# A change to a kernel

A Trainium2 kernel in raw Bass. Each change is traced through the code before it is run; then its result is given, and at the end why.

## The inputs

From the reference program:

~~~python
D_MODEL = 1024
BATCH = 1
SEQ = 1024
DEPTH = 1
CHUNK = 64
Q_BLOCK = 128
A_HEADS = 8
A_HEAD_DIM = 64
B_Q_HEADS = 16
B_KV_HEADS = 2
B_GROUP = B_Q_HEADS // B_KV_HEADS
B_HEAD_DIM = 64
WINDOW = 128
WINDOW_CHUNKS = WINDOW // CHUNK
NUM_BUCKETS = 32
MAX_DISTANCE = 128
TOTAL_HEADS = A_HEADS + B_Q_HEADS
D_FF = 4 * D_MODEL
DEEPNORM_ALPHA = (2 * DEPTH) ** 0.25
DEEPNORM_BETA = (8 * DEPTH) ** -0.25
LN_EPS = 1e-5
NEG_INF = -1e30
A_QK_WIDTH = A_HEADS * 2 * A_HEAD_DIM
A_V_WIDTH = A_HEADS * 2 * A_HEAD_DIM
B_Q_WIDTH = B_Q_HEADS * B_HEAD_DIM
B_KV_WIDTH = B_KV_HEADS * B_HEAD_DIM
IN_WIDTH = 2 * A_QK_WIDTH + A_V_WIDTH + B_Q_WIDTH + 2 * B_KV_WIDTH + 2 * D_MODEL
kernel_name = 'hybrid_diffattn_swa_sink_gated_deepnorm'
_drawn_inputs = setup_inputs
def setup_inputs(seed: int = 0) -> dict:
    key = jax.random.key(seed)
    ks = jax.random.split(key, 24)
    nrm = jax.random.normal
    f_in = D_MODEL ** -0.5
    col_scale = jnp.concatenate([
        jnp.ones((2 * A_QK_WIDTH,)), jnp.full((A_V_WIDTH,), DEEPNORM_BETA),
        jnp.ones((B_Q_WIDTH + B_KV_WIDTH,)), jnp.full((B_KV_WIDTH,), DEEPNORM_BETA),
        jnp.ones((2 * D_MODEL,))]) * f_in
    return {
        'x': nrm(ks[0], (BATCH, SEQ, D_MODEL)),
        'ln_in_g': 1.0 + 0.02 * nrm(ks[1], (D_MODEL,)),
        'ln_in_b': 0.02 * nrm(ks[2], (D_MODEL,)),
        'rel_bias': 0.5 * nrm(ks[3], (NUM_BUCKETS, TOTAL_HEADS)),
        'w_in': nrm(ks[4], (DEPTH, D_MODEL, IN_WIDTH)) * col_scale,
        'lambda_q1': 0.1 * nrm(ks[5], (DEPTH, A_HEAD_DIM)),
        'lambda_k1': 0.1 * nrm(ks[6], (DEPTH, A_HEAD_DIM)),
        'lambda_q2': 0.1 * nrm(ks[7], (DEPTH, A_HEAD_DIM)),
        'lambda_k2': 0.1 * nrm(ks[8], (DEPTH, A_HEAD_DIM)),
        'subln_g': 1.0 + 0.02 * nrm(ks[9], (DEPTH, 2 * A_HEAD_DIM)),
        'sinks': 0.5 * nrm(ks[10], (DEPTH, B_Q_HEADS)),
        'w_branch_a': nrm(ks[11], (DEPTH, A_V_WIDTH, D_MODEL)) * (DEEPNORM_BETA * A_V_WIDTH ** -0.5),
        'w_branch_b': nrm(ks[12], (DEPTH, B_Q_WIDTH, D_MODEL)) * (DEEPNORM_BETA * B_Q_WIDTH ** -0.5),
        'w_out': nrm(ks[13], (DEPTH, D_MODEL, D_MODEL)) * (DEEPNORM_BETA * f_in),
        'ln1_g': 1.0 + 0.02 * nrm(ks[14], (DEPTH, D_MODEL)),
        'ln1_b': 0.02 * nrm(ks[15], (DEPTH, D_MODEL)),
        'w_ff1': nrm(ks[16], (DEPTH, D_MODEL, D_FF)) * (DEEPNORM_BETA * f_in),
        'w_ff2': nrm(ks[17], (DEPTH, D_FF, D_MODEL)) * (DEEPNORM_BETA * D_FF ** -0.5),
        'ln2_g': 1.0 + 0.02 * nrm(ks[18], (DEPTH, D_MODEL)),
        'ln2_b': 0.02 * nrm(ks[19], (DEPTH, D_MODEL)),
    }
def setup_inputs(seed=0):
    import zlib
    import numpy as np
    out = dict(_drawn_inputs(seed))
    spreads = {}
    factors = {'lambda_q1': 200.0,
     'lambda_k1': 5.041,
     'lambda_q2': 7.362,
     'lambda_k2': 8.0,
     'subln_g': 26.971,
     'sinks': 200.0,
     'w_branch_b': 14.882,
     'ln1_g': 7.881,
     'ln1_b': 7.885,
     'ln2_g': 24.738,
     'ln2_b': 24.024}
    for name, (base, spread) in spreads.items():
        noise = np.random.default_rng([zlib.crc32(name.encode()), seed]).standard_normal(out[name].shape)
        drawn = base * np.exp(spread * noise) if base else spread * noise
        out[name] = __import__('jax').numpy.asarray(drawn.astype(out[name].dtype))
    for name, factor in factors.items():
        out[name] = (out[name] * factor).astype(out[name].dtype)
    return out
~~~

## The kernel

This version passes the check below. Parts that the changes do not touch are left out, as marked.

~~~python
import math
from contextlib import ExitStack
import numpy as np
import concourse.bass as bass
from concourse import mybir
F32 = mybir.dt.float32
F32R = mybir.dt.float32r
ALU = mybir.AluOpType
ACT = mybir.ActivationFunctionType
P = 128
SEQ = 1024
DM = 1024
KT = DM // P
NT = SEQ // P
HALF = 512
CHUNK = 64
HD = 64
# ... lines 18 to 30 left out
Q_A, K_A, V_A, Q_B, K_B, V_B, G_A, G_B = 0, 1024, 2048, 3072, 4096, 4224, 4352, 5376
TILES = ([(k, h) for h in range(A_HEADS) for k in ("qa", "ka", "va")]
         + [("kb", 0), ("vb", 0)] + [("qb", j) for j in range(B_PAIRS)]
         + [(kind, c) for kind in ("gb", "mb", "ga", "ma") for c in range(KT)]
         + [("ff", n) for n in range(2 * FF_STEPS)])
TILE = {t: n for n, t in enumerate(TILES)}
FF0 = TILE[("ff", 0)]
# ... lines 38 to 45 stand in the diff
        ORDER += [(_n, 0), (_n + 1, 0), (_n, 1), (_n + 1, 1)]
POS = {o: g for g, o in enumerate(ORDER)}
LAST = [max(POS[(_n, 0)], POS[(_n, 1)]) for _n in range(len(TILES))]
B_GROUP = POS[(TILE[("qb", 0)], 1)]
def freed(kind_by_act, group):
    return sum((TILES[ORDER[g][0]][0] in FREED_BY_ACT) == kind_by_act for g in range(group + 1))
def count_of(kinds, group):
# ... lines 53 to 60 stand in the diff
            if _h > 0:
                BATCHES += [("pa", _h - 1, NT - 1, b) for b in range(2)]
            BATCHES += [("va", _h, b) for b in range(2)]
        else:
            BATCHES += [("pa", _h, _i - 1, b) for b in range(1 + (_i - 1) // 4)]
BATCHES += [("pa", A_HEADS - 1, NT - 1, b) for b in range(2)]
BATCHES += [("vb", 0, b) for b in range(2)]
BATCHES += [("pb", s, b) for s in range(B_STEPS) for b in range(2 if s % NT else 1)]
BATCHES += [(kind, t, b) for kind in ("ya", "h1") for t in range(NT) for b in range(2)]
BATCH = {b: n for n, b in enumerate(BATCHES)}
# ... lines 71 to 74 left out
def program(nc, x, ln_in_g, ln_in_b, rel_bias, w_in, lambda_q1, lambda_k1, lambda_q2, lambda_k2, subln_g, sinks,
            w_branch_a, w_branch_b, w_out, ln1_g, ln1_b, w_ff1, w_ff2, ln2_g, ln2_b, bucket_onehot, identity, out):
    h_spill = nc.dram_tensor("h_spill", (SEQ, DM), F32, kind="Internal").ap()
# ... lines 78 to 81 left out
    with ExitStack() as ctx:
        def sb(name, shape, dt=F32):
            return ctx.enter_context(nc.sbuf_tensor(name, shape, dt))
        def sem(name):
            return ctx.enter_context(nc.semaphore(name))
        y_at = -(-nc.sbuf_base // 32) * 32
        y = [sb("y_hi", [P, KT, SEQ], F32R), sb("y_lo", [P, KT, SEQ], F32R)]
        aux = [nc.alloc_sbuf_tensor_at(f"aux{i}", [P, 2, SEQ], F32, offset=y_at + (i * KT + 6) * SEQ * 4) for i in range(2)]
        hT = [sb("hT_hi", [P, KT, SEQ], F32R), sb("hT_lo", [P, KT, SEQ], F32R)]
        res = sb("res", [P, NT, DM])
        mix = sb("mix", [P, 4, SEQ])
        w_raw = sb("w_raw", [P, KT, P])
        w = [sb("w_hi", [P, 2, KT, P], F32R), sb("w_lo", [P, 2, KT, P], F32R)]
        o_buf = sb("o_buf", [P, DM])
        bias_b_buf = sb("bias_b_buf", [P, DM])
        bias_b = [t[:, 0:768].rearrange("p (j m k) -> p j m k", j=2, m=2) for t in (bias_b_buf, o_buf)]
        ident = sb("ident", [P, P])
        small = sb("small", [P, 260])
# ... lines 100 to 108 left out
        s_b = mix[:, 0:2, :].rearrange("p s k -> p (s k)")[:, 0:1568].rearrange("p (s c k) -> p s c k", s=2, c=4)
        p_b = mix[:, 2:4, 0:768]
        o_sum = o_buf[:, 0:512].rearrange("p (s e) -> p s e", s=2)
        o_rows = o_buf[:, 512:1024].rearrange("p (s e) -> p s e", s=4)
# ... lines 113 to 119 stand in the diff
        lam_rows = mix[:, 3, 600:600 + 4 * HD].rearrange("p (n d) -> p n d", n=4)
        ln_late = [o_buf[:, :], bias_b_buf[:, :]]
        u = [t[:, 0:4, :].rearrange("p (s n) q -> p s n q", n=2) for t in y]
        w2 = [t[:, 4:8, :].rearrange("p (s n) c -> p s n c", n=2) for t in y]
        w2_raw = mix[:, 0:2, :]
        u_full = mix[:, 2:4, :]
        eps = small[:, 0:1]
        neg_lam = small[:, 1:2]
        sub_g = small[:, 2:3]
        lam_e = small[:, 4:8]
        sink = small[:, 8:24]
        mean_var = small[:, 240:248]
        rstd = small[:, 252:256]
        stats = small[:, 30:42]
        mx = small[:, 42:50].rearrange("p (s m c) -> p s m c", s=2, m=2)
        neg_max = small[:, 50:54].rearrange("p (s m) -> p s m", s=2)
        sums = small[:, 54:58].rearrange("p (s m) -> p s m", s=2)
        inv = small[:, 58:62].rearrange("p (s m) -> p s m", s=2)
        coef = small[:, 62:64]
        neg_mean = small[:, 248:252]
        sink_b, neg_sink = (small[:, 160 + 16 * n:176 + 16 * n].rearrange("p (g c) -> p g c", c=4) for n in range(2))
        mx4, neg_max4, sums4, inv4 = (small[:, 192 + 8 * n:200 + 8 * n].rearrange("p (s c) -> p s c", s=2) for n in range(4))
        sq_sum = small[:, 72:136].rearrange("p (t h) -> p t h", h=A_HEADS)
        std = small[:, 256:260]
        banks = [ctx.enter_context(nc.psum_tensor(f"bank{i}", [P, HALF], F32)) for i in range(8)]
        GEMM, SC, TR, PV = banks[0:2], banks[2:5], banks[5:7], banks[7]
# ... lines 146 to 151 stand in the diff
        w_hi_done = sem("w_hi_done")
        w_lo_done = sem("w_lo_done")
        gemm_done = sem("gemm_done")
        freed_act = sem("freed_act")
# ... lines 156 to 159 left out
        tr_lo = sem("tr_lo")
# ... lines 161 to 176 left out
        std_done = sem("std_done")
        var_ready = sem("var_ready")
        ln_centred = sem("ln_centred")
        ln_gain = sem("ln_gain")
        ln_done = sem("ln_done")
        spilled = sem("spilled")
        line_done = sem("line_done")
        line_sb_done = sem("line_sb_done")
# ... lines 185 to 221 left out
        def w_source(kind, n):
            cols = {"qa": Q_A, "ka": K_A, "va": V_A, "kb": K_B, "vb": V_B, "ga": G_A, "gb": G_B}
# ... lines 224 to 238 left out
            return [(w_raw[:, g * 4:g * 4 + 4, :], src[:, g * 4:g * 4 + 4, :]) for g in range(2)]
        def row(a):
            a = a if len(a.shape) == 1 else a[0]
            return a.partition_broadcast(P)
        def probs_tiles(batch):
# ... lines 244 to 246 left out
                return [(n, s_a[:, i % 2, 0, (4 * b + n) * P:(4 * b + n + 1) * P]) for n in range(min(4, i + 1 - 4 * b))]
            if kind == "pb":
                _, s, b = batch
# ... lines 250 to 256 stand in the diff
            return [(n, src[:, (4 * batch[2] + n) * P:(4 * batch[2] + n + 1) * P]) for n in range(4)]
        def batch_views(batch, part):
            kind, n = batch[0], BATCH[batch]
            bank = TR[n % 2][:, :].rearrange("p (n q) -> p n q", q=P)
# ... lines 261 to 264 left out
            if kind == "pb":
                _, s, b = batch
                width = 512 if b == 0 else 256
                return [(pT_b[s % 2][part][:, 512 * b:512 * b + width], TR[n % 2][:, 0:width])]
            if kind == "va":
                b = batch[2]
                return [(v_a[:, 4 * b:4 * b + 4, part, :], bank[:, :, :])]
            if kind == "vb":
                tiles = slice(4 * batch[2], 4 * batch[2] + 4)
# ... lines 274 to 280 stand in the diff
            def load_weights(n):
                if n >= 1:
                    sp.wait_ge(w_lo_done, n)
                for dst, src in w_source(*TILES[n]):
                    sp.dma_start(dst, src).then_inc(raw_loaded, 16)
# ... lines 286 to 309 stand in the diff
                if h >= 2:
                    sp.wait_ge(scores_read, SCORE[("a", h - 1, 0, 0, 0)])
                sp.dma_start(bias_a[:, h % 2, SEQ - 2 * P:SEQ], skewed(h, -P, 2 * P)).then_inc(bias_loaded[h % 2], 16)
            def load_residual(t):
                sp.wait_ge(merged_lo, 2 * (t + 1))
                sp.dma_start(res[:, t, :], h_spill[t * P:(t + 1) * P, :]).then_inc(res_loaded[t], 16)
# ... lines 316 to 325 left out
            for n in range(2, FF0):
                kind, i = TILES[n]
                load_weights(n)
# ... lines 329 to 340 stand in the diff
                if kind == "qb" and i in (2, 4, 6):
                    load_bias_b(i // 2)
                if n >= 3 and TILES[n - 3][0] == "mb":
                    c = TILES[n - 3][1]
                    sp.wait_ge(freed_dve, freed(False, 2 * (n - 3) + 1))
                    sp.dma_start(mix_spill[c], mix[:, c % 4, :]).then_inc(mix_stored[c % 4], 16)
# ... lines 347 to 349 left out
                    sp.dma_start(res[:, c, :], o_spill[c * P:(c + 1) * P, :]).then_inc(o_loaded[c], 16)
                if kind == "ga" and i >= 4:
                    sp.wait_ge(mix_stored[i - 4], 32)
                    sp.dma_start(mix[:, i - 4, :], mix_spill[i - 4]).then_inc(mix_loaded[i - 4], 16)
                if n >= 3 and TILES[n - 3][0] == "ma" and TILES[n - 3][1] < 4:
                    c = TILES[n - 3][1]
                    sp.wait_ge(mixed, 2 * (c + 1))
                    sp.dma_start(mix[:, c, :], mix_spill[c + 4]).then_inc(mix_loaded[c], 16)
                if kind == "ma" and i == KT - 1:
                    load_weights(n + 1)
                    for t in range(NT):
# ... lines 361 to 364 left out
                        sp.dma_start(mix[:, t % 4, :], w_out[0, t * P:(t + 1) * P, :]).then_inc(wo_loaded[t], 16)
# ... lines 366 to 371 left out
                    sp.dma_start(ln_late[0], row(ln1_g)).then_inc(late_loaded, 16)
                    sp.dma_start(ln_late[1], row(ln1_b)).then_inc(late_loaded, 16)
            ff1 = w_ff1[0].rearrange("(t p) c -> p t c", p=P)
            ff2 = w_ff2[0].rearrange("(n p) c -> p n c", p=P)
            def load_step(s, tiles=2):
# ... lines 377 to 379 left out
                for n in range(tiles):
                    sp.wait_ge(w_lo_done, s * 2 + (FF0 + n + 1))
                    for g in range(2):
                        sp.dma_start(w_raw[:, g * 4:g * 4 + 4, :], ff1[:, g * 4:g * 4 + 4, bass.ds(col[n], P)]).then_inc(raw_loaded, 16)
# ... lines 384 to 394 left out
            for t in range(NT):
                sp.wait_ge(ln_done, 2 * NT + t + 1)
                sp.dma_start(out[0, t * P:(t + 1) * P, :], res[:, t, :]).then_inc(stored, 16)
            sp.wait_ge(stored, 16 * NT)
            sp.wait_ge(spilled, 16 * NT)
# ... lines 400 to 403 left out
        def _(pe):
# ... lines 405 to 408 left out
            def group(n, half, kts=range(KT)):
                g = POS[(n, half)]
                if kts[0] == 0:
                    pe.wait_ge(w_lo_done, n + 1)
                    if g >= 2:
                        act = TILES[ORDER[g - 2][0]][0] in FREED_BY_ACT
                        pe.wait_ge(freed_act if act else freed_dve, freed(act, g - 2))
                right = y if TILES[n][0] in ("ma", "mb") else hT
                for t in kts:
                    mm = three(GEMM[g % 2][:, :], [a[:, n % 2, t, :] for a in w],
                               [a[:, t, half * HALF:(half + 1) * HALF] for a in right], t == 0, t == KT - 1)
                if kts[-1] == KT - 1:
                    mm.then_inc(gemm_done, 1)
            def transposes(batch):
                n = BATCH[batch]
                if n >= 2:
                    pe.wait_ge(tr_lo, n - 1)
                for at, src in probs_tiles(batch):
                    mm = pe.transpose(TR[n % 2][:, at * P:(at + 1) * P], src, ident[:, :])
                mm.then_inc(tr_done, 1)
            def scores(units, k_slot, pieces):
                if units[1] >= 3:
                    pe.wait_ge(scores_read, units[1] - 2)
                for queries, keys, at in pieces:
                    for left, right in ((0, 0), (0, 1), (1, 0)):
                        for m in range(2):
                            rows = slice(m * HD, (m + 1) * HD)
                            mm = pe.matmul(SC[units[m] % 3][:, at:at + keys.stop - keys.start], queries[left][rows],
                                           k[right][rows, k_slot, keys], start=not (left or right), stop=left == 1)
                            if left == 1 and at == pieces[-1][2]:
# ... lines 439 to 458 stand in the diff
                if n:
                    pe.wait_ge(pv_read, n)
                for t in range(i + 1):
                    pe.matmul(PV[:, 0:2 * P], pT[0][:, t, :], v_a[:, t, :, :], start=t == 0, stop=False)
                    mm = pe.matmul(PV[:, 0:P], pT[1][:, t, :], v_a[:, t, 0, :], start=False, stop=t == i)
                mm.then_inc(pv_done, 1)
            for h in range(A_HEADS):
                at = 0
                for i in range(NT):
# ... lines 468 to 485 left out
                    if i == 0:
                        pe.wait_ge(freed_act, freed(True, LAST[TILE[("va", h)]]))
# ... lines 488 to 508 left out
            def attend_b(s):
# ... lines 510 to 519 left out
                for n, v in enumerate(values):
                    mm = three(PV[:, 0:2 * P], v, [t[:, n * 2 * P:(n + 1) * 2 * P] for t in pT_b[s % 2]], n == 0, n == len(values) - 1)
# ... lines 522 to 548 left out
            for n in range(KT):
                pe.wait_ge(merged_lo, 2 * n + 2)
                pe.wait_ge(*wo_split(n))
                for g in range(4):
                    t, half = g // 2, g % 2
                    mm = three(RING[g][:, :], [a[:, n, t * P:(t + 1) * P] for a in hT],
# ... lines 555 to 562 left out
            for t in range(2, NT):
                for half in range(2):
                    pe.wait_ge(ring_read, ring - 3)
                    for n in range(KT):
                        mm = three(RING[ring % 4][:, :], [a[:, n, t * P:(t + 1) * P] for a in hT],
# ... lines 568 to 573 left out
            def hidden(s, n, half):
                pe.wait_ge(w_lo_done, s * 2 + (FF0 + n + 1))
                pe.wait_ge(freed_dve, s * 4 + (MLP_FREED + 2 * n + half - 1))
                for t in range(KT):
                    mm = three(GEMM[half][:, :], [a[:, n, t, :] for a in w],
                               [a[:, t, half * HALF:(half + 1) * HALF] for a in hT], t == 0, t == KT - 1)
                mm.then_inc(gemm_done, 1)
            def result(s, slot):
                pe.wait_ge(u_lo, s * 4)
                pe.wait_ge(w2_lo, s)
                for g in range(2 * NT):
                    t, half = g // 2, g % 2
                    pe.wait_ge(ring_read, s * 2 * NT + (g - 3))
                    for n in range(2):
                        mm = three(RING[g % 4][:, :], [a[:, slot, n, t * P:(t + 1) * P] for a in u],
                                   [a[:, slot, n, half * HALF:(half + 1) * HALF] for a in w2], n == 0, n == 1)
                    mm.then_inc(ring_done, 1)
            for n in range(2):
                for half in range(2):
# ... lines 593 to 596 left out
                    if n == 0:
                        pe.wait_ge(tr_lo, BATCH[("h1", 4 * half + 3, 1)] + 1)
# ... lines 599 to 610 left out
        def _(act):
            splits = [0]
            def split_weights(upto):
                while splits[0] <= min(upto, len(TILES) - 1):
                    n = splits[0]
                    act.wait_ge(raw_loaded, 32 * (n + 1))
                    if n >= 2:
                        act.wait_ge(gemm_done, LAST[n - 2] + 1)
                    act.activation(w[0][:, n % 2], w_raw[:, :, :], ACT.Copy).then_inc(w_hi_done, 1)
                    splits[0] += 1
            def batch_hi(batch, scale=1.0):
                act.wait_ge(tr_done, BATCH[batch] + 1)
                for dst, src in batch_views(batch, 0):
                    ins = act.activation(dst, src, ACT.Copy, scale=scale)
                ins.then_inc(tr_hi, 1)
            def group_hi(n, half):
                kind, h = TILES[n]
                g = POS[(n, half)]
                act.wait_ge(gemm_done, g + 1)
                cols = slice(half * HALF, (half + 1) * HALF)
                src = GEMM[g % 2][:, :]
                if kind == "qa":
                    act.activation(q[0][:, h % 2, cols], src, ACT.Copy, scale=SCALE).then_inc(qk_hi, 1)
                elif kind == "qb":
                    act.activation(q_b[0][:, half, h % 2, :], src, ACT.Copy, scale=SCALE).then_inc(qk_hi, 1)
                elif kind in ("ka", "kb"):
                    act.activation(k[0][:, h % 2, cols], src, ACT.Copy).then_inc(qk_hi, 1)
                elif kind in ("va", "vb"):
                    act.activation(vT[:, cols], src, ACT.Copy).then_inc(freed_act, 1)
                else:
                    act.activation(res[:, h, cols], src, ACT.Sigmoid).then_inc(freed_act, 1)
# ... lines 642 to 679 stand in the diff
                act.dma_start(o_spill[i * P:(i + 1) * P, h * P:(h + 1) * P], o_rows[:, n % 4, :]).then_inc(o_stored[n % 4], 16)
            def out_rows(n, h, i):
                act.wait_ge(pv_read, n + 1)
                act.wait_ge(inv_ready, n + 1)
                if n >= 4:
                    act.wait_ge(o_stored[n % 4], 16 * (n // 4))
                act.activation(o_rows[:, n % 4, :], o_sum[:, n % 2, 0:P], ACT.Copy, scale=inv[:, i % 2, 0:1]).then_inc(o_scaled, 1)
                if n >= 1:
                    act.wait_ge(sq_done, n)
                act.activation(unused[:, :], o_sum[:, n % 2, 0:P], ACT.Square, scale=inv[:, i % 2, 0:1],
# ... lines 690 to 694 left out
            for h in range(A_HEADS):
                at = 0
                for i in range(NT):
# ... lines 698 to 702 left out
                    for m in range(2):
                        e = act.activation(s_a[:, i % 2, m, 0:(i + 1) * P], s_a[:, i % 2, m, 0:(i + 1) * P], ACT.Exp,
                                           bias=neg_max[:, i % 2, m:m + 1], accum_out=sums[:, i % 2, m:m + 1])
# ... lines 706 to 732 left out
            for s in range(B_STEPS):
# ... lines 734 to 736 left out
                for c in range(4):
                    e = act.activation(s_b[:, slot, c, first:193], s_b[:, slot, c, first:193], ACT.Exp,
                                       bias=neg_max4[:, slot, c:c + 1], accum_out=sums4[:, slot, c:c + 1])
# ... lines 740 to 756 left out
            for kind in ("b", "a"):
# ... lines 758 to 771 left out
                for c in range(KT):
                    split_weights(TILE[("m" + kind, c)] + 1)
                    if kind == "a":
                        for half in range(2):
# ... lines 776 to 779 left out
                            cols = slice(half * HALF, (half + 1) * HALF)
# ... lines 781 to 790 left out
            def act_step(s, slot, split=(0, 1)):
                for n in range(2):
                    if n in split:
                        act.wait_ge(gemm_done, s * 4 + 2 * (FF0 + n))
                        act.wait_ge(raw_loaded, s * 64 + 32 * (FF0 + n + 2))
                        act.activation(w[0][:, 1 - n], w_raw[:, :, :], ACT.Copy).then_inc(w_hi_done, 1)
                    if n == 0:
                        act.wait_ge(ring_done, max(s, 1) * 2 * NT if isinstance(s, int) else s * 2 * NT)
                        act.wait_ge(w2_loaded, s * 16 + 16)
                        act.activation(w2[0][:, slot], w2_raw, ACT.Copy).then_inc(w2_hi, 1)
                    for half in range(2):
                        act.wait_ge(u_full_done, s * 4 + (2 * n + half + 1))
                        cols = slice(half * HALF, (half + 1) * HALF)
                        act.activation(u[0][:, slot, n, cols], u_full[:, n, cols], ACT.Copy).then_inc(u_hi, 1)
# ... lines 805 to 814 left out
        def _(pool):
            splits = [0]
            def split_weights(upto):
                while splits[0] <= min(upto, len(TILES) - 1):
                    n = splits[0]
                    pool.wait_ge(w_hi_done, n + 1)
                    pool.tensor_tensor(w[1][:, n % 2], w_raw[:, :, :], w[0][:, n % 2].bitcast(F32), ALU.subtract).then_inc(w_lo_done, 1)
                    splits[0] += 1
            def gain(g, t):
                pool.tensor_tensor(res[:, t, :], res[:, t, :], g, ALU.mult).then_inc(ln_gain, 1)
            def bias_a_rest(h):
                slot = h % 2
# ... lines 827 to 841 stand in the diff
            pool.wait_ge(scores_read, SCORE[("b", 0, 0, 0, 0)])
            for part in range(2):
                pool.memset(v_side[part].bitcast(F32), 0.0).then_inc(v_zero, 1)
            pool.wait_ge(pv_done, A_HEADS * NT)
# ... lines 846 to 852 left out
            for s in range(B_STEPS):
# ... lines 854 to 860 left out
                pool.tensor_tensor(p_b[:, slot, 0:HALF].rearrange("p (c k) -> p c k", c=4), s_b[:, slot, :, CHUNK:192],
                                   inv4[:, slot, :].unsqueeze(2).broadcast_to([P, 4, P]), ALU.mult).then_inc(pb_scaled, 1)
# ... lines 863 to 868 left out
            for n in WO_POOL:
                pool.wait_ge(wo_hi, n + 1)
                pool.tensor_tensor(y[1][:, n, :], mix[:, n % 4, :], y[0][:, n, :].bitcast(F32), ALU.subtract).then_inc(wo_lo[0], 1)
            def pool_step(s, slot, split=(0, 1)):
                for n in range(2):
                    if n in split:
                        pool.wait_ge(w_hi_done, s * 2 + (FF0 + n + 2))
                        pool.tensor_tensor(w[1][:, 1 - n], w_raw[:, :, :], w[0][:, 1 - n].bitcast(F32), ALU.subtract).then_inc(w_lo_done, 1)
                    if n == 0:
                        pool.wait_ge(w2_hi, s + 1)
                        pool.tensor_tensor(w2[1][:, slot], w2_raw, w2[0][:, slot].bitcast(F32), ALU.subtract).then_inc(w2_lo, 1)
                    for half in range(2):
                        pool.wait_ge(u_hi, s * 4 + (2 * n + half + 1))
                        cols = slice(half * HALF, (half + 1) * HALF)
                        pool.tensor_tensor(u[1][:, slot, n, cols], u_full[:, n, cols], u[0][:, slot, n, cols].bitcast(F32),
                                           ALU.subtract).then_inc(u_lo, 1)
# ... lines 885 to 892 left out
            for t in range(NT):
                pool.wait_ge(std_done, 2 * NT + t + 1)
                gain(ln_late[0], t)
        @block.vector
        def _(dve):
            ticks = [0]
            def link(ins):
                ticks[0] += 1
                ins.then_inc(dve_chain, 1)
                dve.wait_ge(dve_chain, ticks[0])
            def batch_lo(batch, scale=None):
                dve.wait_ge(tr_hi, BATCH[batch] + 1)
                for (dst, src), (hi, _) in zip(batch_views(batch, 1), batch_views(batch, 0)):
                    if scale is None:
                        ins = dve.tensor_tensor(dst, src, hi.bitcast(F32), ALU.subtract)
                    else:
                        ins = dve.scalar_tensor_tensor(dst, src, scale, hi.bitcast(F32), ALU.mult, ALU.subtract)
                ins.then_inc(tr_lo, 1)
            def qk_lo(n, half):
                kind, h = TILES[n]
                g = POS[(n, half)]
                dve.wait_ge(qk_hi, count_of(("qa", "ka", "kb", "qb"), g))
                cols = slice(half * HALF, (half + 1) * HALF)
                if kind == "qb":
                    hi, lo = (t[:, half, h % 2, :] for t in q_b)
                else:
                    hi, lo = (t[:, h % 2, cols] for t in (q if kind == "qa" else k))
                dve.scalar_tensor_tensor(lo, GEMM[g % 2][:, :], 1.0 if kind in ("ka", "kb") else SCALE, hi.bitcast(F32), ALU.mult, ALU.subtract).then_inc(freed_dve, 1)
            def moments(n, t):
                s = n % 4
                for half in range(2):
                    ins = dve.bn_stats(stats[:, 6 * half:6 * half + 6], res[:, t, half * HALF:(half + 1) * HALF])
# ... lines 925 to 930 stand in the diff
                    dve.wait_ge(var_ready, n + 1)
                    dve.scalar_tensor_tensor(res[:, t, :], res[:, t, :], neg_mean[:, s:s + 1], ln_late[0], ALU.add, ALU.mult).then_inc(ln_gain, 1)
                dve.wait_ge(std_done, n + 1)
# ... lines 934 to 953 stand in the diff
            link(ins)
            for m in range(2):
                ins = dve.reduce_sum(lam_e[:, m:m + 1], lam_rows[:, 2 * m, :], mybir.AxisListType.X)
            ins.then_inc(lam_dve, 1)
            dve.tensor_scalar(sub_g, sub_g, 1.0 - LAMBDA_INIT, None, ALU.mult)
            dve.tensor_copy(sink_b.rearrange("p g (j m) -> p g j m", m=2), sink.rearrange("p (m g j) -> p g j m", m=2, j=2))
            dve.tensor_scalar(neg_sink.rearrange("p g (j m) -> p g j m", m=2), sink.rearrange("p (m g j) -> p g j m", m=2, j=2), -1.0, None, ALU.mult)
            dve.wait_ge(lam_act, 1)
# ... lines 962 to 969 stand in the diff
                    dve.wait_ge(o_scaled, n - 1)
                if 2 <= n < A_HEADS * NT + 2:
                    dve.wait_ge(sq_done, min(n - 1, A_HEADS * NT))
                dve.tensor_reduce(o_sum[:, n % 2, 0:P], PV[:, 0:2 * P].rearrange("p (r e) -> p e r", r=2),
                                  mybir.AxisListType.X, ALU.add).then_inc(pv_read, 1)
            for h in range(A_HEADS):
                at = 0
                dve.wait_ge(bias_ready, h + 1)
                link(dve.memset(bias_a[0:CHUNK, h % 2, SEQ - CHUNK:SEQ], MASKED))
                for i in range(NT):
# ... lines 980 to 986 left out
                    for c in range(chunks):
                        for m in range(2):
# ... lines 989 to 992 left out
                            dve.tensor_tensor_reduce(out=s_a[:, slot, m, lo:hi], in0=SC[n % 3][:, 0:hi - lo],
                                                     in1=bias_a[:, h % 2, off + lo:off + hi], scale=1.0, scalar=MASKED,
                                                     op0=ALU.add, op1=ALU.max, accum_out=mx[:, slot, m, c:c + 1]).then_inc(scores_read, 1)
# ... lines 996 to 998 left out
                    dve.tensor_scalar(neg_max[:, slot, :], mx[:, slot, :, 0], -1.0, None, ALU.mult).then_inc(max_ready, 1)
# ... lines 1000 to 1008 left out
                    dve.scalar_tensor_tensor(p[0], p[1], coef[:, slot:slot + 1], p[0], ALU.mult, ALU.add).then_inc(probs_ready, 1)
# ... lines 1010 to 1054 left out
            def gated(kind, c, half, dst):
                g = POS[(TILE[(kind, c)], half)]
                cols = slice(half * HALF, (half + 1) * HALF)
                dve.wait_ge(gemm_done, g + 1)
                dve.tensor_tensor(dst[:, c % 4 if dst is mix else c, cols], GEMM[g % 2][:, :], res[:, c, cols], ALU.mult).then_inc(freed_dve, 1)
            def merged_low(n):
                c, cols = n // 2, slice(n % 2 * HALF, (n % 2 + 1) * HALF)
# ... lines 1062 to 1091 left out
            for c in range(KT):
                for half in range(2):
                    cols = slice(half * HALF, (half + 1) * HALF)
# ... lines 1095 to 1108 left out
            for t in range(NT):
                dve.wait_ge(res_loaded[t], 16)
                for half in range(2):
                    cols = slice(half * HALF, (half + 1) * HALF)
# ... lines 1113 to 1125 left out
            def square(s, n, half):
                cols = slice(half * HALF, (half + 1) * HALF)
# ... lines 1128 to 1134 left out
            def dve_step(s):
# ... lines 1136 to 1138 left out
                for g in range(2 * NT):
                    t, cols = g // 2, slice(g % 2 * HALF, (g % 2 + 1) * HALF)
                    dve.wait_ge(ring_done, s * 2 * NT + (g + 1))
                    if isinstance(s, int) and s == 1:
                        ins = dve.scalar_tensor_tensor(res[:, t, cols], res[:, t, cols], ALPHA, RING[g % 4][:, :], ALU.mult, ALU.add)
                    else:
                        ins = dve.tensor_tensor(res[:, t, cols], res[:, t, cols], RING[g % 4][:, :], ALU.add)
# ... lines 1146 to 1153 left out
            for t in range(NT + 2):
                if t < NT:
                    for half in range(2):
                        cols, g = slice(half * HALF, (half + 1) * HALF), 2 * t + half
# ... lines 1158 to 1171 left out
    half, exact = BUCKETS // 2, BUCKETS // 4
# ... lines 1173 to 1177 left out
def kernel(**inputs):
# ... lines 1179 to 1184 left out
    constants = {"bucket_onehot": bucket_table(), "identity": _np.eye(P, dtype=_np.float32)}
# ... lines 1186 to 1193 left out
~~~

## The check

Each version is built for the chip and then run in the instruction-level simulator with its race detector on. The run must end, and the outputs must be finite and agree with the reference within bounds. A version can fail by a data race, a semaphore race, a deadlock, NaN or inf, wrong values, a read of memory that it has not written, or a refusal by the build. The simulator fills memory that was never written with NaN and refuses most reads of bytes that still belong to an earlier tile.

## Change 1, to the kernel above

~~~diff
--- before.py
+++ after.py
@@ -38,8 +38,10 @@
 FREED_BY_ACT = ("va", "vb", "ga", "gb")
 WO_POOL = (2, 4, 6)
 B_STEPS = B_PAIRS // 2 * NT
-ORDER = []
+ORDER = [(0, 0), (1, 0), (0, 1), (1, 1)]
 for _n, (_kind, _i) in enumerate(TILES):
+    if _n < 2:
+        continue
     if _kind != "qb":
         ORDER += [(_n, 0), (_n, 1)]
     elif _i % 2 == 0:
@@ -53,8 +55,6 @@
     return sum(TILES[ORDER[g][0]][0] in kinds for g in range(group + 1))
 MLP_FREED = freed(False, 2 * FF0 - 1)
 BATCHES = []
-for _t in range(NT):
-    BATCHES += [("h0", _t, b) for b in range(2)]
 for _h in range(A_HEADS):
     for _i in range(NT):
         if _i == 0:
@@ -113,7 +113,10 @@
         s_a = mix[:, 0:4, :].rearrange("p (s m) k -> p s m k", m=2)
         vT = aux[0][:, 0, :]
         bias_a = aux[1][:, 0:2, :]
-        ln_in = [mix[:, 0, :], mix[:, 1, :]]
+        ln_in = [bias_b_buf[:, :], aux[0][:, 1, :]]
+        gb_rows = mix[0:2 * KT, 2, HALF:HALF + P]
+        gb_cols = small[:, 224:224 + 2 * KT]
+        h_full = mix[:, 0:2, :].rearrange("p s (j q) -> p (s j) q", j=2)
         line_sb = mix[0:A_HEADS + B_HEADS, 2, 0:LINE]
         onehot = mix[0:BUCKETS, 3, 0:LINE]
         table = mix[0:BUCKETS, 3, 512:512 + A_HEADS + B_HEADS]
@@ -146,6 +149,15 @@
         RING = [banks[2], banks[3], banks[4], banks[7]]
         ln_in_loaded = sem("ln_in_loaded")
         table_loaded = sem("table_loaded")
+        gb_loaded = sem("gb_loaded")
+        gb_turned = sem("gb_turned")
+        gb_ready = sem("gb_ready")
+        h_turned = sem("h_turned")
+        h_hi = sem("h_hi")
+        h_full_done = sem("h_full_done")
+        h_lo = sem("h_lo")
+        rstd_ready = sem("rstd_ready")
+        h_rows = sem("h_rows")
         const_loaded = sem("const_loaded")
         x_loaded = [sem(f"x_loaded{t}") for t in range(NT)]
         raw_loaded = sem("raw_loaded")
@@ -250,7 +262,7 @@
                 if b == 0:
                     return [(2 * m + j, p_b[:, s % 2, (2 * j + m) * P:(2 * j + m + 1) * P]) for m in range(2) for j in range(2)]
                 return [(j, p_b[:, s % 2, HALF + j * P:HALF + (j + 1) * P]) for j in range(2)]
-            if kind in ("h0", "ya", "h1"):
+            if kind in ("ya", "h1"):
                 _, t, b = batch
                 return [(n, res[:, t, (4 * b + n) * P:(4 * b + n + 1) * P]) for n in range(4)]
             src = vT
@@ -274,7 +286,7 @@
                 return ([(v_main[part].rearrange("p t (g e) -> p t g e", e=HD)[:, tiles, 0:3:2, :], bank.rearrange("p t (g e) -> p t g e", g=2))]
                         + [(v_side[part][g * HD:(g + 1) * HD, tiles, g * HD:(g + 1) * HD], bank[CHUNK:P, :, g * HD:(g + 1) * HD]) for g in range(2)])
             _, t, b = batch
-            dst = hT if kind in ("h0", "h1") else y
+            dst = hT if kind == "h1" else y
             return [(dst[part][:, 4 * b:4 * b + 4, t * P:(t + 1) * P], bank[:, :, :])]
         @block.sync
         def _(sp):
@@ -286,24 +298,27 @@
             def constants(signal, *pairs):
                 for dst, src in pairs:
                     sp.dma_start(dst, src).then_inc(signal, 16)
+            def by_tile(a):
+                a = a if len(a.shape) == 1 else a[0]
+                return a.rearrange("(t p) -> t p", p=P)
             for t in range(NT):
                 sp.dma_start(res[:, t, :], x[0, t * P:(t + 1) * P, :]).then_inc(x_loaded[t], 16)
                 if t == 0:
-                    sp.dma_start(ln_in[0], row(ln_in_g)).then_inc(ln_in_loaded, 16)
-                    sp.dma_start(ln_in[1], row(ln_in_b)).then_inc(ln_in_loaded, 16)
-                if t == 1:
+                    constants(gb_loaded, (gb_rows[0:KT], by_tile(ln_in_g)), (gb_rows[KT:2 * KT], by_tile(ln_in_b)))
                     constants(table_loaded, (ident[:, :], identity), (onehot, bucket_onehot), (table, rel_bias))
-                if t == 4:
+                if t == 3:
                     load_weights(0)
             constants(const_loaded, (sink, row(sinks)), (sub_g, subln_g.rearrange("o e -> e o")),
                       *[(lam_rows[:, n, :], row(a)) for n, a in enumerate((lambda_q1, lambda_k1, lambda_q2, lambda_k2))])
             load_weights(1)
+            constants(ln_in_loaded, (ln_in[0], row(ln_in_g)), (ln_in[1], row(ln_in_b)))
             sp.wait_ge(line_sb_done, 1)
             sp.dma_start(bias_line, line_sb).then_inc(line_dram, 16)
             sp.wait_ge(line_dram, 16)
-            for g in range(3):
+            def repeat_lines(g):
                 sp.dma_start(bias_rows[8 * g:8 * g + 8],
                              bass.AP(bias_line.tensor, 8 * g * LINE, [[LINE, 8], [0, P], [1, LINE]])).then_inc(rows_dram[g], 16)
+            repeat_lines(0)
             def skewed(head, first, n):
                 return bass.AP(bias_rows.tensor, head * P * LINE + NEAR + first, [[LINE - 1, P], [1, n]])
             def load_bias_a(h):
@@ -329,12 +344,16 @@
                 if n == 2:
                     sp.wait_ge(rows_dram[0], 16)
                     load_bias_a(0)
-                    for t in range(NT):
-                        sp.wait_ge(ln_done, t + 1)
-                        sp.dma_start(h_spill[t * P:(t + 1) * P, :], res[:, t, :]).then_inc(spilled, 16)
+                if 3 <= n < 3 + NT:
+                    t = n - 3
+                    sp.wait_ge(h_rows, t + 1)
+                    sp.dma_start(h_spill[t * P:(t + 1) * P, :], res[:, t, :]).then_inc(spilled, 16)
+                if n in (4, 5):
+                    repeat_lines(n - 3)
                 if kind == "qa" and i >= 1:
                     load_bias_a(i)
-                if kind == "va" and i == 1:
+                if kind == "qa" and i == 4:
+                    sp.wait_ge(spilled, 16 * NT)
                     sp.wait_ge(rows_dram[1], 16)
                     sp.wait_ge(rows_dram[2], 16)
                     load_bias_b(0)
@@ -439,20 +458,34 @@
                                 mm.then_inc(scores_done, 1)
             pe.wait_ge(table_loaded, 3 * 16)
             pe.matmul(GEMM[0][0:A_HEADS + B_HEADS, 0:LINE], table, onehot, start=True, stop=True).then_inc(line_done, 1)
-            for t in range(NT):
-                pe.wait_ge(ln_done, t + 1)
-                for b in range(2):
-                    transposes(("h0", t, b))
-                if t == 4:
-                    pe.wait_ge(line_sb_done, 1)
-                    pe.wait_ge(tr_lo, 8)
-                    group(0, 0)
-            for n in range(3):
-                if n == 0:
-                    pe.wait_ge(tr_lo, 16)
-                else:
-                    group(n, 0)
-                group(n, 1)
+            pe.wait_ge(gb_loaded, 2 * 16)
+            pe.transpose(PV[:, 0:2 * KT], gb_rows, ident[0:2 * KT, 0:2 * KT]).then_inc(gb_turned, 1)
+            def turn_tokens(half, kt):
+                n = half * KT + kt
+                if n >= 2:
+                    pe.wait_ge(h_hi, n - 1)
+                    pe.wait_ge(h_full_done, n - 1)
+                for t in range(4):
+                    if kt == 0:
+                        pe.wait_ge(ln_done, 4 * half + t + 1)
+                    mm = pe.transpose(TR[n % 2][:, t * P:(t + 1) * P], res[:, 4 * half + t, kt * P:(kt + 1) * P], ident[:, :])
+                mm.then_inc(h_turned, 1)
+            for kt in range(2):
+                turn_tokens(0, kt)
+            pe.wait_ge(line_sb_done, 1)
+            for half in range(2):
+                for kt in range(KT):
+                    pe.wait_ge(h_lo, half * KT + kt + 1)
+                    group(0, half, [kt])
+                    if kt + 2 < KT:
+                        turn_tokens(half, kt + 2)
+                group(1, half, range(4))
+                if half == 0:
+                    for kt in range(2):
+                        turn_tokens(1, kt)
+                group(1, half, range(4, KT))
+            for half in range(2):
+                group(2, half)
             def attend_a(h, i):
                 n = h * NT + i
                 pe.wait_ge(tr_lo, BATCH[("pa", h, i, i // 4)] + 1)
@@ -642,38 +675,56 @@
             def deviation(n):
                 act.wait_ge(var_ready, n + 1)
                 act.activation(std[:, n % 4:n % 4 + 1], mean_var[:, 2 * (n % 4) + 1:2 * (n % 4) + 2], ACT.Sqrt, bias=eps).then_inc(std_done, 1)
-            def root(n, t):
-                deviation(n)
-                act.activation(res[:, t, :], res[:, t, :], ACT.Identity, bias=neg_mean[:, n % 4:n % 4 + 1]).then_inc(ln_centred, 1)
+            def normed(t):
+                s = t % 4
+                act.wait_ge(rstd_ready, t + 1)
+                act.activation(res[:, t, :], res[:, t, :], ACT.Identity, bias=neg_mean[:, s:s + 1], scale=rstd[:, s:s + 1]).then_inc(ln_done, 1)
+            def tokens_hi(half, kt):
+                n = half * KT + kt
+                act.wait_ge(h_turned, n + 1)
+                act.activation(hT[0][:, kt, half * HALF:(half + 1) * HALF], TR[n % 2][:, :], ACT.Identity,
+                               bias=gb_cols[:, KT + kt:KT + kt + 1], scale=gb_cols[:, kt:kt + 1]).then_inc(h_hi, 1)
             def centre_last(t):
                 n = 2 * NT + t
                 act.wait_ge(mean_ready, t + 1)
                 act.activation(res[:, t, :], res[:, t, :], ACT.Identity, bias=neg_mean[:, n % 4:n % 4 + 1]).then_inc(ln_centred, 1)
-                act.wait_ge(ln_centred, NT + t + 1)
+                act.wait_ge(ln_centred, t + 1)
                 act.activation(mix[:, 2, :], res[:, t, :], ACT.Square, accum_out=mean_var[:, 2 * (n % 4) + 1:2 * (n % 4) + 2]).then_inc(sq_done, 1)
                 act.wait_ge(sq_done, A_HEADS * NT + t + 1)
                 act.activation(std[:, n % 4:n % 4 + 1], mean_var[:, 2 * (n % 4) + 1:2 * (n % 4) + 2], ACT.Sqrt, bias=eps, scale=1.0 / DM).then_inc(std_done, 1)
             act.wait_ge(eps_ready, 1)
-            for t in range(NT):
-                root(t, t)
+            for t in range(4):
+                deviation(t)
                 if t == 0:
                     act.wait_ge(line_done, 1)
                     act.activation(line_sb, GEMM[0][0:A_HEADS + B_HEADS, 0:LINE], ACT.Copy).then_inc(line_sb_done, 1)
-                if t in (5, 7):
-                    split_weights(t // 6)
-                if t >= 2:
-                    for b in range(2):
-                        batch_hi(("h0", t - 2, b))
-            for t in (NT - 2, NT - 1):
-                for b in range(2):
-                    batch_hi(("h0", t, b))
+                else:
+                    normed(t - 1)
+            split_weights(0)
+            normed(3)
+            act.wait_ge(gb_ready, 1)
+            for kt in range(KT):
+                tokens_hi(0, kt)
+                if kt % 2:
+                    deviation(4 + kt // 2)
+                    if kt > 1:
+                        normed(3 + kt // 2)
+                if kt == 4:
+                    split_weights(1)
+            normed(NT - 1)
+            group_hi(0, 0)
+            for kt in range(KT):
+                if kt == 2:
+                    group_hi(1, 0)
+                tokens_hi(1, kt)
             act.wait_ge(lam_dve, 1)
             act.activation(lam_e[:, 2:4], lam_e[:, 0:2], ACT.Exp).then_inc(lam_act, 1)
-            for n in range(3):
-                if n >= 1:
-                    split_weights(n + 1)
-                for half in range(2):
-                    group_hi(n, half)
+            group_hi(0, 1)
+            split_weights(2)
+            group_hi(1, 1)
+            split_weights(3)
+            for half in range(2):
+                group_hi(2, half)
             def store_rows(n):
                 h, i = n // NT, n % NT
                 act.wait_ge(o_scaled, n + 1)
@@ -827,15 +878,26 @@
                 pool.wait_ge(bias_loaded[slot], 16 * (h // 2 + 1))
                 pool.tensor_copy(bias_a[:, slot, 0:SEQ - 2 * P], bias_a[:, slot, SEQ - 2 * P:SEQ - 2 * P + 1].broadcast_to([P, SEQ - 2 * P])).then_inc(bias_ready, 1)
             pool.memset(eps, EPS).then_inc(eps_ready, 1)
-            pool.wait_ge(ln_in_loaded, 32)
-            for t in range(NT):
-                pool.wait_ge(ln_centred, t + 1)
+            split_weights(0)
+            for half in range(2):
+                for kt in range(KT):
+                    n = half * KT + kt
+                    cols = slice(half * HALF, (half + 1) * HALF)
+                    pool.wait_ge(h_full_done, n + 1)
+                    pool.wait_ge(h_hi, n + 1)
+                    pool.tensor_tensor(hT[1][:, kt, cols], h_full[:, n % 4, :], hT[0][:, kt, cols].bitcast(F32), ALU.subtract).then_inc(h_lo, 1)
+            splits[0] = 2
+            def rows(t):
+                if t == 0:
+                    pool.wait_ge(ln_in_loaded, 32)
+                    pool.wait_ge(h_turned, 2 * KT)
                 gain(ln_in[0], t)
-                if t == 5:
-                    split_weights(0)
-            split_weights(1)
+                pool.wait_ge(ln_gain, t + 1)
+                pool.tensor_tensor(res[:, t, :], res[:, t, :], ln_in[1], ALU.add).then_inc(h_rows, 1)
             for n in range(2, TILE[("qb", 1)] + 1):
                 split_weights(n)
+                if n - 2 < NT:
+                    rows(n - 2)
                 kind, i = TILES[n]
                 if kind == "qa" and i >= 1 or n == 2:
                     bias_a_rest(i)
@@ -925,6 +987,19 @@
                 link(ins)
                 link(dve.bn_aggr(mean_var[:, 2 * s:2 * s + 2], stats))
                 dve.tensor_scalar(neg_mean[:, s:s + 1], mean_var[:, 2 * s:2 * s + 1], -1.0, None, ALU.mult).then_inc(var_ready, 1)
+            def scales(t):
+                s = t % 4
+                dve.wait_ge(std_done, t + 1)
+                link(dve.reciprocal(rstd[:, s:s + 1], std[:, s:s + 1]))
+                dve.wait_ge(var_ready, t + 1)
+                dve.tensor_tensor(neg_mean[:, s:s + 1], neg_mean[:, s:s + 1], rstd[:, s:s + 1], ALU.mult).then_inc(rstd_ready, 1)
+            def tokens_full(half, kt):
+                n = half * KT + kt
+                dve.wait_ge(h_turned, n + 1)
+                if n >= 4:
+                    dve.wait_ge(h_lo, n - 3)
+                dve.tensor_scalar(h_full[:, n % 4, :], TR[n % 2][:, :], gb_cols[:, kt:kt + 1], gb_cols[:, KT + kt:KT + kt + 1],
+                                  ALU.mult, ALU.add).then_inc(h_full_done, 1)
             def norm(n, t, shift):
                 s = n % 4
                 if NT <= n < 2 * NT:
@@ -934,20 +1009,33 @@
                 link(dve.reciprocal(rstd[:, s:s + 1], std[:, s:s + 1]))
                 dve.wait_ge(ln_gain, n + 1)
                 dve.scalar_tensor_tensor(res[:, t, :], res[:, t, :], rstd[:, s:s + 1], shift, ALU.mult, ALU.add).then_inc(ln_done, 1)
-            for t in range(NT + 2):
-                if t < NT:
-                    dve.wait_ge(x_loaded[t], 16)
-                    moments(t, t)
-                if t == 2:
-                    dve.wait_ge(ln_in_loaded, 32)
-                if t >= 2:
-                    norm(t - 2, t - 2, ln_in[1])
-                if t >= 4:
-                    for b in range(2):
-                        batch_lo(("h0", t - 4, b))
-            for t in (NT - 2, NT - 1):
-                for b in range(2):
-                    batch_lo(("h0", t, b))
+            def moments_in(t):
+                dve.wait_ge(x_loaded[t], 16)
+                moments(t, t)
+            for t in range(4):
+                moments_in(t)
+                if t == 1:
+                    dve.wait_ge(gb_turned, 1)
+                    dve.tensor_copy(gb_cols, PV[:, 0:2 * KT]).then_inc(gb_ready, 1)
+                if t:
+                    scales(t - 1)
+            scales(3)
+            dve.wait_ge(gb_ready, 1)
+            for kt in range(KT):
+                tokens_full(0, kt)
+                if kt % 2:
+                    moments_in(4 + kt // 2)
+                    if kt > 1:
+                        scales(3 + kt // 2)
+                if kt == 5:
+                    dve.wait_ge(w_hi_done, 2)
+                    dve.tensor_tensor(w[1][:, 1], w_raw[:, :, :], w[0][:, 1].bitcast(F32), ALU.subtract).then_inc(w_lo_done, 1)
+            scales(NT - 1)
+            qk_lo(0, 0)
+            for kt in range(KT):
+                if kt == 2:
+                    qk_lo(1, 0)
+                tokens_full(1, kt)
             dve.wait_ge(const_loaded, 6 * 16)
             for m in range(2):
                 ins = dve.tensor_tensor(lam_rows[:, 2 * m, :], lam_rows[:, 2 * m, :], lam_rows[:, 2 * m + 1, :], ALU.mult)
@@ -962,8 +1050,7 @@
             link(dve.tensor_tensor(neg_lam, lam_e[:, 3:4], lam_e[:, 2:3], ALU.subtract))
             link(dve.tensor_scalar(neg_lam, neg_lam, -LAMBDA_INIT, None, ALU.add))
             for n in range(2):
-                for half in range(2):
-                    qk_lo(n, half)
+                qk_lo(n, 1)
             def sum_halves(n):
                 dve.wait_ge(pv_done, n + 1)
                 if n >= 2:
~~~

### Trace

1. Hunks in order.
- `ORDER` starts (0,0),(1,0),(0,1),(1,1); the `h0` batches leave `BATCHES`.
- `ln_in` moves to `bias_b_buf` and `aux[0][:, 1, :]`; new views are `gb_rows` (mix row 2, 512:640), `gb_cols` (small 224:240) and `h_full` (mix rows 0 and 1, four slots of 512).
- Nine semaphores are added. `probs_tiles` and `batch_views` lose `h0`.
- SP: loads, spills and `repeat_lines` move; `load_bias_b(0)` moves to qa 4.
- PE: `gb_rows` is transposed into PV, `turn_tokens` writes TR, and groups 0 and 1 are split by k-tile.
- ACT: `normed`, `tokens_hi`, and a lower `ln_centred` count.
- Pool: the low part of hT, then `rows`. DVE: `scales`, `tokens_full`, one weight split.

2. Group order. POS is (0,0)=0, (1,0)=1, (0,1)=2, (1,1)=3. PE issues group(0,0) in eight pieces, then group(1,0) in two pieces around two turns, then (0,1), (1,1) and (2,0). group(0,1) waits `freed_dve` 1, group(1,1) waits 2, and group(2,0) waits 3. DVE gives these in the order qk_lo(0,0), (1,0), (0,1), (1,1), and ACT's `group_hi` has the same order. `count_of` gives 1, 2, 3, 4, so the counts agree.

3. Small memory. `neg_max4` and its family end at 224, `gb_cols` ends at 240, and `mean_var` begins at 240. No bytes are shared. `gb_rows` starts at column 512 of mix row 2. The line matmul fills at most one bank, so `line_sb` ends by 512. `lam_rows`, `onehot` and `table` are in row 3.

4. Gain columns. PE waits `table_loaded` 48, which covers `ident`, and `gb_loaded` 32. The [16,128] transpose gives [128,16] in PV. DVE waits `gb_turned` and copies; ACT and DVE both wait `gb_ready`. The written bytes precede each read. A GpSimd read of PSUM does not occur, because Pool takes `h_full` from SBUF.

5. Statistics slots. Does `moments_in(4)` overwrite `neg_mean` slot 0 while `normed(0)` reads it? DVE reaches it after `tokens_full(0, 1)`, which waits `h_turned` 2. PE raised that only after `ln_done` 1 to 4. Closed. `deviation(4)` waits `var_ready` 5, later than `scales(0)`. `scales` links the reciprocal and waits `var_ready` before its product.

6. TR reuse by PE. For n=2, `h_hi` and `h_full_done` must be 1, so tile 0 has been read by both. For n=8 they must be 7, for n=15 they must be 14. The writer against both readers is ordered.

7. `h_full` reuse. n=4 waits `h_lo` 1 and n=15 waits `h_lo` 12; slot n%4 is free each time. The later `s_a` writes follow scores, which follow PE's wait on `h_lo` 16.

8. Weights. `w_lo_done` 1 comes from Pool, 2 from DVE (`w_hi_done` 2 at kt 5), 3 from Pool. DVE's increment follows ACT's split 1, which waits `raw_loaded` 64, which follows SP's wait on `w_lo_done` 1. Pool's third follows `raw_loaded` 96, which follows SP's wait on 2. No wait can be met by a different increment. `splits[0] = 2` keeps Pool from repeating tile 1.

9. Cycles. PE's group(0,0,[0]) needs `w_lo_done` 1 and `h_lo` 1; ACT splits tile 0 before `tokens_hi`, and Pool splits first. At kt 4 ACT needs raw tile 1, which SP loads after `w_lo_done` 1. At kt 7 DVE's `scales(7)` needs `std_done` 8, given by ACT's `deviation(7)` before `normed(6)`; `normed(6)` needs `rstd_ready` 7, which DVE gives first. In half 1, `turn_tokens(1, 1)` needs `h_hi` 8 only. ACT's `group_hi(1, 0)` comes after tokens_hi(1,1), and PE finishes that group without needing later tiles. No cycle appears.

10. Spill. Pool's `rows(t)` waits `ln_in_loaded` 32 and `h_turned` 16, so PE has read `res`. SP at n=3 waits `h_rows` 1, made in Pool's n=2 trip; at n=10 it waits 8, made at n=9, whose raw tile is already loaded. At n=12 SP waits `spilled` 128 before it overwrites `bias_b_buf`. `ln_centred` now counts only the last norm, so t+1 is right; `ln_gain` still gets eight here.

11. `aux[0][:, 1, :]`. `vT` is row 0 of that tile. `unused`, the pT and v views are defined in left-out lines, so an overlap there cannot be judged.

12. Readers of TR against each other. ACT's `tokens_hi` has `act.wait_ge(h_turned, n + 1)` and reads `TR[n % 2][:, :]`. DVE's `tokens_full` has `dve.wait_ge(h_turned, n + 1)`, for n>=4 also `h_lo` n-3, and reads the same `TR[n % 2][:, :]`. Is anything between them? `tokens_full` does not wait `h_hi`, and `tokens_hi` does not wait `h_full_done`. The old `batch_lo` did wait `tr_hi`. For n=0, PE's one increment releases both engines, each reading 512 columns over all 128 partitions of one bank. At n=4, DVE's extra wait is `h_lo` 1, long met, because PE itself waits `h_lo` 3 before turning tile 4. So the two reads run together on many tiles.

13. Does a pair of reads count? The Trainium skill's PSUM page says two different engines on one bank and quadrant collide, ScalarE reads with VectorE reads included, with an error and wrong data for the readers. Nothing on this path prevents it. Whether the race detector flags a read pair is the open part; plain memory hazard rules would not, a bank rule would.

14. Operand forms. The ACTIVATE with `[P, 1]` bias and scale and the `tensor_scalar` with two fp32 pointer scalars are legal, and `h_full` is fp32 in SBUF. Values: x·rstd − mean·rstd, then g·z+b on the transposed rows, equals the reference norm.

15. Weighing. Counts, slots, weights and values all close. The one fault met on printed lines is the unordered ACT and DVE reading of `TR[n % 2]`, first at n=0, before any output. The forecast is a PSUM bank conflict, with real doubt about how strictly read pairs are checked; if they are let through, the version should pass.

Verdict before the run: it fails with a data race (chance of passing: 45 in 100).

### Result

The version failed with a data race.

~~~text
PsumBankConflict: PSUM bank conflict (core 0): Activation READ(bank5) and the earlier DVE READ(bank5) both use PSUM bank 5, partitions 0-31, and nothing orders them: the earlier instruction is DVE instruction #26 and engine Activation is only synchronized with DVE instructions through #25.
Prior Instruction I-11338 : DVE TensorScalarPtr wait:S[h_turned]>=1 out=[dt.float32@mix_set:[[4096, 128], [1, 512]]] in=[dt.float32@bank5_set:[[512, 128], [1, 512]], dt.float32@small_set+224:[[260, 128], [1, 1]], dt.float32@small_set+232:[[260, 128], [1, 1]]] op0=AluOpType.mult reverse0=False op1=AluOpType.add reverse1=False apply_transpose=False is_tensor_scalar_addr=False is_scalar_tensor_tensor=False is_tensor_tensor_scan=False negate_second_output=False  update:S[h_full_done]++1
Current Instruction I-8616 : ACT Activation wait:S[h_turned]>=1 out=[dt.float32r@hT_hi_set:[[8192, 128], [1, 512]]] in=[dt.float32@bank5_set:[[512, 128], [1, 512]], dt.float32@small_set+232:[[260, 128], [1, 1]], dt.float32@small_set+224:[[260, 128], [1, 1]], 0] func=ActivationFunctionType.Identity  update:S[h_hi]++1
~~~

## Trying a fix

Step 12 found this fault. The current reader is ACT's `tokens_hi` and the earlier one is DVE's `tokens_full`; both carry `h_turned` >= 1, so n=0, and read `bank5`, which is `TR[0]`. A repair can make one reader wait for the other at every n; DVE, as in `batch_lo`, can wait for `h_hi`.

~~~diff
--- before.py
+++ after.py
@@ -996,5 +996,5 @@
             def tokens_full(half, kt):
                 n = half * KT + kt
-                dve.wait_ge(h_turned, n + 1)
+                dve.wait_ge(h_hi, n + 1)
                 if n >= 4:
                     dve.wait_ge(h_lo, n - 3)
~~~

`h_hi` n+1 follows ACT's read, which follows `h_turned` n+1, so the new wait covers PE's write and ACT's read in both halves. ACT reaches each `tokens_hi` needing only `scales`, `moments_in` and `qk_lo` results that DVE gives before the matching `tokens_full`, so no cycle appears. The remaining risk is a hidden overlap of `aux[0][:, 1, :]` or `res` with a user in left-out lines. Chance of passing: 84 in 100.

The patched version passed the check.

The pass confirms that the new `h_hi` wait orders the two readers without a deadlock; the patched version was not run on a chip. The patch cures the fault and gives up the overlap of the two reads. A wait on `h_full_done` in `tokens_hi` is the mirror. The forecast's "needing only `scales`, `moments_in` and `qk_lo` results" is false: `tokens_hi` also needs `gb_ready`, and `turn_tokens` needs `h_full_done` n-1 from an earlier `tokens_full`. Its risk about `aux[0][:, 1, :]` and `res` was a guess at left-out lines.

## Why change 1 failed

The rule is in the Trainium skill's PSUM page and in the message: two engines on one bank and quadrant conflict, reads against reads included. In the kernel above `batch_lo` waits `tr_hi` before it reads the bank, and that protected the pair.

A run on a chip could go wrong: the same page reports ScalarE reads against VectorE reads measured on trn2, with an error status and wrong data for colliding readers. This kernel on a chip was not run.

The trace in hindsight. Step 12 decided it.

Step 9 has a false placement: "At kt 7 DVE's `scales(7)` needs `std_done` 8". At kt 7 DVE runs `scales(6)`, since 3 + 7 // 2 is 6; `scales(7)` is `scales(NT - 1)` after the loop. Step 9 also says `turn_tokens(1, 1)` "needs `h_hi` 8 only"; it needs `h_full_done` 8 too. Neither makes a cycle.

The result settles the doubt of steps 13 and 15: the checker does flag two reads of one bank. Step 11 left an overlap in `aux[0]` open because of left-out lines; the patched version passed with those views unchanged, so the check met no such fault.

To carry over. When two different engines access one PSUM bank and quadrant, check that waits order the two accesses, directly or through another engine; a pair of reads needs an order too.
